# A change to a kernel

A Trainium2 kernel in raw Bass. Each change is traced through the code before it is run; then its result is given, and at the end why.

## The inputs

From the reference program:

~~~python
D_MODEL = 1024
BATCH = 1
SEQ = 1024
DEPTH = 1
CHUNK = 64
Q_BLOCK = 128
SB_HEAD_DIM = 64
SB_HEADS = (D_MODEL // 2) // SB_HEAD_DIM
SB_WIDTH = SB_HEADS * SB_HEAD_DIM
GLA_HEADS = 4
GLA_DV = (D_MODEL // 2) // GLA_HEADS
GLA_DK = GLA_DV // 2
GLA_VWIDTH = GLA_HEADS * GLA_DV
GLA_KWIDTH = GLA_HEADS * GLA_DK
GLA_GATE_RANK = 16
GLA_TAU = 16.0
MIX_WIDTH = SB_WIDTH + GLA_VWIDTH
D_FF = 2816
CONV_WIDTH = 3
N_MOD = 6
EPS = 1e-6
IN_SPLITS = (SB_WIDTH, SB_WIDTH, SB_WIDTH,
             GLA_KWIDTH, GLA_KWIDTH, GLA_VWIDTH,
             GLA_VWIDTH, GLA_GATE_RANK)
IN_WIDTH = sum(IN_SPLITS)
HEAD_DIM = 64
SWA_HEADS = 8
SWA_KV_HEADS = 2
SWA_WINDOW = 128
DSA_HEADS = 8
DSA_KV_RANK = 128
IDX_HEADS = 8
IDX_DIM = 64
IDX_TOPK_MAX = 256
DSA_QBLOCK = 128
REL_BUCKETS = 32
REL_MAX_DIST = 128
N_SELF_HEADS = SWA_HEADS + DSA_HEADS
MEM_LEN = 256
MEM_HEADS = 4
MEM_HEAD_DIM = D_MODEL // MEM_HEADS
D_FF_2 = 4 * D_MODEL
DN_ALPHA = (2.0 * DEPTH) ** 0.25
LN_EPS = 1e-5
def setup_inputs(seed=0):
    out = dict(first_inputs(seed))
    for name, value in second_inputs(seed + 1).items():
        if name != "x":
            out[name + "_2"] = value
    return out
def setup_inputs(seed=0):
    import zlib
    import numpy as np
    out = dict(_drawn_inputs(seed))
    spreads = {}
    factors = {'g_gla_out': 6.221,
     'g_norm2': 3.825,
     'b_conv': 7.446,
     'ln_emb_b_2': 4.741,
     'b_in_2': 8.0,
     'swa_sinks_2': 59.432,
     'dsa_kv_norm_g_2': 8.0,
     'idx_k_ln_g_2': 8.0,
     'idx_k_ln_b_2': 8.0,
     'b_o_2': 6.518,
     'ln1_b_2': 5.226,
     'xa_bq_2': 64.0,
     'xa_bkv_2': 8.0,
     'xa_bo_2': 6.676,
     'ln2_b_2': 5.478,
     'b_up_2': 8.0,
     'b_down_2': 8.0,
     'ln3_b_2': 5.589}
    for name, (base, spread) in spreads.items():
        noise = np.random.default_rng([zlib.crc32(name.encode()), seed]).standard_normal(out[name].shape)
        drawn = base * np.exp(spread * noise) if base else spread * noise
        out[name] = __import__('jax').numpy.asarray(drawn.astype(out[name].dtype))
    for name, factor in factors.items():
        out[name] = (out[name] * factor).astype(out[name].dtype)
    return out
~~~

## The kernel

This version passes the check below. Parts that the changes do not touch are left out, as marked.

~~~python
from contextlib import ExitStack
import numpy as np
import concourse.bass as bass
from concourse import mybir
from concourse.alu_op_type import AluOpType as ALU
F = mybir.dt.float32
R = mybir.dt.float32r
U32 = mybir.dt.uint32
I32 = mybir.dt.int32
BF = mybir.dt.bfloat16
ACT = mybir.ActivationFunctionType
AX = mybir.AxisListType.X
ds = bass.ds
P = 128
S = 1024
D = 1024
NT = S // P
KT = D // P
CW = 256
NEG = -1e30
EPS = 1e-6
LN_EPS = 1e-5
ALPHA = 2.0 ** 0.25
# ... lines 24 to 29 stand in the diff
SWA_HEADS, SWA_GROUP = 8, 4
DSA_HEADS, DC = 8, 128
TOPK = 256
BUCKETS, MAX_DIST = 32, 128
MEM, MEM_HEADS, MEM_HD = 256, 4, 256
BAND = 384
class Kernel:
    def __init__(self, nc, ctx, dram):
# ... lines 38 to 40 left out
        self.bank = [self.psum[:, 512 * b:512 * b + 512] for b in range(8)]
        self.x = self.sb(ctx, "residual", [P, NT, D])
        self.ident = self.sb(ctx, "ident", [P, P])
        self.w_raw = [self.sb(ctx, f"w_raw{s}", [P, KT * CW]) for s in range(2)]
        self.w_hi = [self.sb(ctx, f"w_hi{s}", [P, KT * CW], R) for s in range(2)]
        self.w_lo = [self.sb(ctx, f"w_lo{s}", [P, KT * CW], R) for s in range(2)]
        names = ("w_loaded", "w_hi_done", "w_ready", "lin_mm", "lin_evac", "lin_stored")
        self.wsem = {n: [self.sem(f"{n}{s}") for s in range(2)] for n in names}
# ... lines 49 to 51 left out
    def sb(self, ctx, name, shape, dt=F):
        self.named[name] = self.named.get(name, 0) + 1
        if self.named[name] > 1:
            name = f"{name}_{self.named[name]}"
        return ctx.enter_context(self.nc.sbuf_tensor(name, shape, dt))
    def sem(self, name):
        handle = self.nc.alloc_semaphore(name=name)
        self.used_sems.append(handle)
        return handle
    def free_sems(self):
        self.nc.clear_and_free_semaphores(self.used_sems)
        self.nc.all_engine_barrier()
        self.used_sems = []
    def is_dram(self, ap):
        return len(ap.shape) == 1
    def scratch(self, name, shape):
        return self.nc.dram_tensor(name, shape, F, kind="Internal").ap()
def rows(ap, n=P):
    return ap.rearrange("(a n) -> a n", a=1).broadcast_to([n, ap.shape[0]])
def looped(e, n, body, peel=1):
# ... lines 72 to 83 left out
        def _(pool):
            pool.memset(k.ident[:, :], 0.0).then_inc(made, 1)
            pool.wait_ge(made, 1)
            pool.affine_select(out=k.ident[:, :], in_=k.ident[:, :], compare_op=ALU.not_equal,
                               fill=1.0, base=0, pattern=[[-1, P]], channel_multiplier=1).then_inc(made, 1)
            pool.wait_ge(made, 2)
# ... lines 90 to 94 left out
        def _(sp):
            for i in range(NT):
                sp.dma_start(k.x[:, i, :], k.dram["x"][i * P:(i + 1) * P, :]).then_inc(x_in, 16)
            sp.wait_ge(x_in, 16 * NT)
def modulation(k, mod):
    nc, d = k.nc, k.dram
    n = 6 * D // CW
    with ExitStack() as c:
# ... lines 103 to 109 left out
        loaded = [k.sem(f"ada_loaded{s}") for s in range(NS)]
        used = [k.sem(f"ada_used{s}") for s in range(NS)]
        evac = [k.sem(f"ada_evac{s}") for s in range(NS)]
        with nc.Block() as block:
            @block.sync
            def _(sp):
                sp.dma_start(ccol[:, :], d["c"]).then_inc(c_in, 16)
                sp.dma_start(mod[:, :], rows(d["b_ada"])).then_inc(b_in, 16)
                def body(i):
                    for s in range(NS):
                        sp.wait_ge(used[s], i)
                        sp.dma_start(w[s][:, :], d["w_ada"][i * NS + s, :, :]).then_inc(loaded[s], 16)
                looped(sp, n // NS, body)
            @block.gpsimd
            def _(pool):
                pool.memset(ones[:, :], 1.0).then_inc(ones_made, 1)
            @block.scalar
            def _(act):
                act.wait_ge(c_in, 16)
                act.activation(csig[:, :], ccol[:, :], ACT.Silu).then_inc(silu, 1)
            @block.tensor
            def _(pe):
                pe.wait_ge(bc, KT)
                def body(i):
# ... lines 134 to 142 left out
            def _(dve):
                dve.wait_ge(silu, 1)
                dve.wait_ge(ones_made, 1)
                for t in range(KT):
                    dve.tensor_scalar(cb[:, t, :], ones[:, :], csig[:, t:t + 1], None, ALU.mult).then_inc(bc, 1)
                dve.wait_ge(b_in, 16)
                def body(i):
                    for s in range(NS):
                        dve.wait_ge(used[s], i + 1)
                        m = mod[:, ds((i * NS + s) * CW, CW)]
                        dve.tensor_tensor(m, k.bank[s][:, 0:CW], m, ALU.add).then_inc(evac[s], 1)
# ... lines 154 to 159 left out
                dve.wait_ge(bc, KT + 4)
def turn(k, name, src, hh, hl, n_tiles=NT, ahead=None):
    nc = k.nc
    NB = 4
    with ExitStack() as c:
        y = [k.sb(c, f"{name}_y{s}", [P, D]) for s in range(NB)]
        loaded = [k.sem(f"{name}_loaded{s}") for s in range(NB)]
        turned, hi, lo = (k.sem(f"{name}_{x}") for x in ("turned", "hi", "lo"))
        with nc.Block() as block:
            @block.sync
            def _(sp):
                for i in range(n_tiles):
                    if i >= NB:
                        sp.wait_ge(turned, 2 * (i - NB + 1))
                    sp.dma_start(y[i % NB][:, :], src[i * P:(i + 1) * P, :]).then_inc(loaded[i % NB], 16)
                if ahead:
                    ahead.early(sp, "load", 2)
            @block.gpsimd
            def _(pool):
                if ahead:
                    ahead.early(pool, "lo", 2)
            @block.tensor
            def _(pe):
                for n in range(2 * n_tiles):
                    i, half = n // 2, n % 2
# ... lines 185 to 193 left out
            def _(act):
                if ahead:
                    ahead.early(act, "hi", min(1, ahead.early_done["load"]))
                for n in range(2 * n_tiles):
                    i, half = n // 2, n % 2
# ... lines 199 to 204 left out
            def _(dve):
                for n in range(2 * n_tiles):
                    i, half = n // 2, n % 2
                    dst = (slice(None), slice(half * 4, half * 4 + 4), slice(i * P, (i + 1) * P))
# ... lines 209 to 212 left out
def norm(k, name, kind, gain, shift, hh=None, hl=None, out=None, ahead=None):
# ... lines 214 to 223 left out
        sem = lambda x: k.sem(f"{name}_{x}")
# ... lines 225 to 236 left out
        stored = [sem(f"stored{s}") for s in range(NB)] if out is not None else None
        turned, hi, lo = (sem(x) for x in ("turned", "hi", "lo")) if hh is not None else (None,) * 3
# ... lines 239 to 346 left out
    def __init__(self, k, w, n, kind, hh=None, hl=None, width=CW, tokens=S):
        self.k, self.w, self.n, self.kind, self.hh, self.hl = k, w, n, kind, hh, hl
        self.width, self.tokens = width, tokens
# ... lines 350 to 354 left out
        self.s0 = k.next_slot
# ... lines 356 to 362 left out
    def at(self, name, s, count):
        return self.k.wsem[name][s], self.base[name][s] + count
# ... lines 365 to 371 left out
    def early(self, e, what, upto):
        for c in range(self.early_done[what], min(upto, self.n)):
            {"load": self.load, "hi": self.hi, "lo": self.lo}[what](e, c, 0, c ^ self.s0)
        self.early_done[what] = max(self.early_done[what], min(upto, self.n))
    def own(self, what, c):
        return not isinstance(c, int) or c >= self.early_done[what]
    def load(self, sp, c, i, s):
        if not self.own("load", c):
            return
        sp.wait_ge(*self.at("w_ready", s, i))
        sp.dma_start(self.k.w_raw[s][:, 0:KT * self.width], self.w[c, :, :]).then_inc(self.k.wsem["w_loaded"][s], 16)
# ... lines 383 to 389 left out
           .then_inc(self.k.wsem["w_hi_done"][s], 1)
# ... lines 391 to 397 left out
            .then_inc(self.k.wsem["w_ready"][s], 1)
    def split_hi(self, act):
        self.chunks(act, lambda c, i, s: self.hi(act, c, i, s))
    def split_lo(self, pool):
        self.chunks(pool, lambda c, i, s: self.lo(pool, c, i, s))
# ... lines 403 to 430 left out
                mm.then_inc(k.wsem["lin_mm"][s], 1)
        self.chunks(pe, step)
def project(k, name, lin, dst, bias=None, ahead=None):
    nc = k.nc
    n, kind, width = lin.n, lin.kind, lin.width
    with ExitStack() as c:
        stage = [k.sb(c, f"{name}_stage{s}", [P, 8 * width]) for s in range(2)]
        bias_in = k.sem(f"{name}_bias_in")
        stored = [k.sem(f"{name}_stored{s}") for s in range(2)]
# ... lines 440 to 476 left out
            def _(act):
                lin.split_hi(act)
                if ahead:
                    ahead.early(act, "hi", 1)
            @block.gpsimd
            def _(pool):
                lin.split_lo(pool)
                if ahead:
                    ahead.early(pool, "lo", 1)
            @block.tensor
            def _(pe):
                lin.products(pe)
# ... lines 489 to 502 left out
                            e.then_inc(k.wsem["lin_evac"][s], 1)
                        elif bias is None:
                            dve.tensor_copy(stage[s][:, 2 * b * width:2 * (b + 1) * width],
                                            lin.out(s, b)[:, 0:2 * width]).then_inc(k.wsem["lin_evac"][s], 1)
# ... lines 507 to 511 left out
                            e.then_inc(k.wsem["lin_evac"][s], 1)
# ... lines 513 to 518 left out
def project_residual(k, name, lin, gate=None, bias=None, ahead=None):
# ... lines 520 to 526 left out
            def _(sp):
                if bias is not None:
                    sp.dma_start(brow[:, :], rows(bias)).then_inc(bias_in, 16)
                lin.chunks(sp, lambda c, i, s: lin.load(sp, c, i, s))
                if ahead:
                    ahead.early(sp, "load", 2)
            @block.scalar
            def _(act):
                lin.split_hi(act)
                if ahead:
                    ahead.early(act, "hi", 1)
            @block.gpsimd
            def _(pool):
                lin.split_lo(pool)
                if ahead:
                    ahead.early(pool, "lo", 1)
            @block.tensor
            def _(pe):
                lin.products(pe)
# ... lines 546 to 562 left out
                        e.then_inc(k.wsem["lin_evac"][s], 1)
# ... lines 564 to 575 left out
    def at(self, name, s, count):
        return self.k.wsem[name][s], self.base[name][s] + count
    def early(self, e, what, upto):
        for s in range(self.early_done[what], upto):
            if what == "load":
                self.load(e, s, 0, self.first[s])
            else:
                {"hi": self.split_hi, "lo": self.split_lo}[what](e, s, 0)
        self.early_done[what] = max(self.early_done[what], upto)
    def own(self, what, s, use):
        return not isinstance(use, int) or use > 0 or s >= self.early_done[what]
    def load(self, sp, s, use, src):
        if self.own("load", s, use):
            sp.wait_ge(*self.at("w_ready", s, use))
            sp.dma_start(self.k.w_raw[s][:, :], src).then_inc(self.k.wsem["w_loaded"][s], 16)
    def split_hi(self, act, s, use):
        if self.own("hi", s, use):
            act.wait_ge(*self.at("w_loaded", s, 16 * use + 16))
            if isinstance(use, int) and use == 0:
                act.wait_ge(*self.at("lin_mm", s, 0))
            act.activation(self.k.w_hi[s][:, :], self.k.w_raw[s][:, :], ACT.Copy)\
               .then_inc(self.k.wsem["w_hi_done"][s], 1)
    def split_lo(self, pool, s, use):
        if self.own("lo", s, use):
            pool.wait_ge(*self.at("w_hi_done", s, use + 1))
            pool.tensor_tensor(self.k.w_lo[s][:, :], self.k.w_raw[s][:, :], self.k.w_hi[s][:, :].bitcast(F),
                               ALU.subtract).then_inc(self.k.wsem["w_ready"][s], 1)
def up_products(k, pe, hh, hl, mm):
    for f in range(2):
        for half in range(2):
# ... lines 606 to 614 left out
    tile, half = out // 2, out % 2
# ... lines 616 to 622 left out
def ffn_conv(k, wt, w_up, w_down, conv, hh, hl, gate):
# ... lines 624 to 626 left out
    with ExitStack() as c:
        sem = lambda n: k.sem("ffn1_" + n)
# ... lines 629 to 634 left out
        conv_in, padded, up_mm, up_out, conved, silued, prod, mult, a_hi_done, a_lo_done, dn_mm, dn_out, gated = (
            sem(n) for n in ("conv_in", "padded", "up_mm", "up_out", "conved", "silued", "prod", "mult",
                             "a_hi", "a_lo", "dn_mm", "dn_out", "gated"))
        with nc.Block() as block:
# ... lines 639 to 644 left out
                def body(j):
                    g = j + 1
                    wt.load(sp, 0, 2 * g, w_up[2 * g, :, :])
                    wt.load(sp, 0, 2 * g + 1, w_up[2 * g + 1, :, :])
                    wt.load(sp, 1, g, w_down[g, :, :])
# ... lines 650 to 670 left out
                def body(j):
                    g = j + 2
                    up(2 * g)
                    down(g - 1, range(8))
                    up(2 * g + 1)
                    down(g - 1, range(8, 16))
# ... lines 677 to 754 left out
            def _(dve):
                dve.wait_ge(conv_in, 16)
                dve.wait_ge(padded, 2)
                def conv_steps(n, s, first):
# ... lines 759 to 773 left out
                    dve.tensor_tensor(u[s][:, 0, :], u[s][:, 0, :], u[s][:, 1, :], ALU.mult).then_inc(mult, 1)
                def add_down(g, outs):
                    for o in outs:
                        tile, half = o // 2, o % 2
                        cols = slice(half * 512, half * 512 + 512)
# ... lines 779 to 786 left out
                def body(j):
                    g = j + 1
                    add_down(g - 1, range(8))
                    conv_steps(2 * g, 0, False)
                    add_down(g - 1, range(8, 16))
                    conv_steps(2 * g + 1, 1, False)
# ... lines 793 to 795 left out
def ffn_squared_relu(k, wt, w_up, w_down, b_up, b_down, hh, hl):
    nc = k.nc
    G = F2C
    with ExitStack() as c:
        sem = lambda n: k.sem("ffn2_" + n)
# ... lines 801 to 807 left out
        with nc.Block() as block:
            @block.sync
            def _(sp):
                sp.dma_start(bu[:, :], b_up).then_inc(bias_in, 16)
                sp.dma_start(brow[:, :], rows(b_down)).then_inc(bias_in, 16)
                def body(g):
                    wt.load(sp, 0, g, w_up[g, :, :])
                    wt.load(sp, 1, g, w_down[g, :, :])
                looped(sp, G, body)
            @block.tensor
            def _(pe):
                def up(g):
                    pe.wait_ge(*wt.at("w_ready", 0, g + 1))
                    pe.wait_ge(up_out, 4 * g)
                    up_products(k, pe, hh, hl, up_mm)
                def down(g):
                    pe.wait_ge(*wt.at("w_ready", 1, g + 1))
# ... lines 825 to 833 left out
                def body(j):
                    up(j + 2)
                    down(j + 1)
# ... lines 837 to 854 left out
            def _(pool):
                def group(g, more):
# ... lines 857 to 860 left out
                    pool.tensor_tensor(a_lo[:, :, :], r[:, :, :], a_hi[:, :, :].bitcast(F),
                                       ALU.subtract).then_inc(a_lo_done, 1)
# ... lines 863 to 866 left out
            def _(dve):
                dve.wait_ge(bias_in, 32)
                scaled_residual(k, dve, brow[:, :], scaled)
                def square(g):
                    dve.wait_ge(a_lo_done, g)
                    for b in range(4):
                        dve.wait_ge(up_mm, 4 * g + b + 1)
                        dve.tensor_scalar(r[:, b // 2, (b % 2) * 512:(b % 2) * 512 + 512], k.bank[b][:, :],
                                          bu[:, ds(2 * g + b // 2, 1)], 0.0, ALU.add, ALU.max).then_inc(up_out, 1)
                    dve.wait_ge(up_out, 4 * g + 4)
                    dve.tensor_tensor(r[:, :, :], r[:, :, :], r[:, :, :], ALU.mult).then_inc(squared, 1)
# ... lines 878 to 883 left out
                def body(j):
                    square(j + 1)
                    add_down(j)
# ... lines 887 to 889 left out
def pipelined(e, bodies, per, stages):
    deepest = max(lag for lag, _ in stages)
    for m in range(per):
        for lag, stage in stages:
            if m >= lag:
                stage(m - lag, m - lag, 0)
    def body(b):
        for m in range(per):
            for lag, stage in stages:
                pos = (m - lag) % per
                stage((b + 1) * per + m - lag, pos, b + 1 if m >= lag else b)
    looped(e, bodies - 1, body, peel=0)
    for m in range(deepest):
        for lag, stage in stages:
            if m < lag:
                stage(bodies * per + m - lag, (m - lag) % per, bodies - 1)
# ... lines 906 to 912 stand in the diff
        q = [k.sb(c, f"sb_q{s}", [HD, S]) for s in range(2)]
        kk = [k.sb(c, f"sb_k{s}", [HD, S]) for s in range(2)]
        vv = [k.sb(c, f"sb_v{s}", [P, NT, HD]) for s in range(2)]
        soft = [k.sb(c, f"sb_soft{s}", [P, S]) for s in range(2)]
        wgt = [k.sb(c, f"sb_wgt{s}", [P, S]) for s in range(2)]
        wT = [k.sb(c, f"sb_wT{s}", [P, NT, P]) for s in range(2)]
# ... lines 919 to 925 stand in the diff
        stored = [sem(f"stored{s}") for s in range(2)]
        z_done, step_a, soft_done, plus, masked, summed, diff, cut, w_done, turned, wT_done, pv, out = (
            sem(n) for n in ("z", "act_step", "soft", "plus", "masked", "summed", "diff", "cut", "w",
                             "turned", "wT", "pv", "out"))
# ... lines 930 to 935 stand in the diff
                def load(j, s):
                    h = 2 * j + s
                    reached(sp, out, NT * (h - 1))
                    sp.dma_start(q[s][:, :], qkT[ds(h * HD, HD), :]).then_inc(loaded[s], 16)
                    sp.dma_start(kk[s][:, :], qkT[ds(SB_HEADS * HD + h * HD, HD), :]).then_inc(loaded[s], 16)
                    sp.dma_start(vv[s][:, :, :], v[:, ds(h * HD, HD)].rearrange("(i p) d -> p i d", p=P))\
                      .then_inc(loaded[s], 16)
                def store(j, s):
# ... lines 944 to 962 stand in the diff
                pool.memset(limit[:, :], 0.0).then_inc(made, 1)
                pool.memset(eighth[:, :], HD ** -0.5).then_inc(made, 1)
# ... lines 965 to 968 left out
                pool.wait_ge(made, 5)
                def scale_q(n, pos, j):
# ... lines 971 to 984 stand in the diff
                    s, i = pos // NT, pos % NT
                    L = (i + 1) * P
# ... lines 987 to 994 left out
                def turn_w(n, pos, j):
# ... lines 996 to 998 left out
                    for b in range(i + 1):
                        mm = pe.transpose(k.bank[4 + b // 4][:, (b % 4) * P:(b % 4 + 1) * P],
                                          wgt[par(pos)][:, b * P:(b + 1) * P], k.ident[:, :])
                    mm.then_inc(turned, 1)
# ... lines 1003 to 1014 stand in the diff
                def softplus_part(n, pos, j):
                    L = (pos % NT + 1) * P
                    e = soft[par(pos)][:, 0:L]
# ... lines 1018 to 1024 left out
                def weights(n, pos, j):
                    L = (pos % NT + 1) * P
                    act.wait_ge(cut, n + 1)
                    act.activation(wgt[par(pos)][:, 0:L], wgt[par(pos)][:, 0:L], ACT.Exp).then_inc(w_done, 1)
                def copy_turned(n, pos, j):
                    i = pos % NT
                    act.wait_ge(turned, n + 1)
                    reached(act, pv, n - 1)
# ... lines 1033 to 1039 stand in the diff
                def suffix(n, pos, j):
                    i = pos % NT
                    L = (i + 1) * P
# ... lines 1043 to 1049 left out
                    dve.tensor_tensor(w[:, L - P:L], w[:, L - P:L], keep[:, :], ALU.mult).then_inc(masked, 1)
# ... lines 1051 to 1054 left out
                    dve.tensor_tensor(w[:, 0:L], zs(pos, 0, L), w[:, 0:L], ALU.subtract).then_inc(diff, 1)
                def output(n, pos, j):
                    s, i = pos // NT, pos % NT
# ... lines 1058 to 1065 stand in the diff
    NC = S // CHUNK
    with ExitStack() as c:
        sem = lambda n: k.sem("gla_" + n)
# ... lines 1069 to 1071 left out
        gg = k.sb(c, "gla_gate", [P, NT, VW])
# ... lines 1073 to 1094 left out
        stored = [sem(f"stored{s}") for s in range(2)]
# ... lines 1096 to 1098 left out
        with nc.Block() as block:
            @block.sync
            def _(sp):
                sp.dma_start(f[:, :, :], gf.rearrange("(i p) n -> p i n", p=P)).then_inc(in_f, 16)
                sp.wait_ge(made, 2)
                sp.dma_start(wfg[0:RANK, :], w_fg).then_inc(in_w, 16)
                sp.dma_start(wfg[RANK:RANK + 1, :], b_fg.rearrange("(a n) -> a n", a=1)).then_inc(in_w, 16)
# ... lines 1106 to 1113 left out
                for i in range(NT):
                    sp.wait_ge(o_done, 4 * (i + 1))
                    sp.dma_start(mix[i * P:(i + 1) * P, :], o[i % 2][:, :]).then_inc(stored[i % 2], 16)
# ... lines 1117 to 1119 left out
            def _(pool):
# ... lines 1121 to 1134 left out
                for i in range(NT):
                    pool.wait_ge(in_g, 32)
                    pool.wait_ge(silued, i + 1)
                    pool.tensor_tensor(gg[:, i, :], gg[:, i, :], grow[:, :], ALU.mult).then_inc(gated, 1)
            @block.tensor
            def _(pe):
                pe.wait_ge(in_f, 16)
                for i in range(NT):
                    reached(pe, f_copied, i)
                    pe.transpose(TURN[0:RANK, 0:P], f[:, i, :], k.ident[:, :]).then_inc(f_turned, 1)
                pe.wait_ge(in_w, 32)
                pe.wait_ge(made, 9)
                for i in range(NT):
# ... lines 1148 to 1153 left out
                    pe.matmul(SUF[:, 0:KW], later[:, :], la[i % 2][:, :], start=True, stop=True)\
                      .then_inc(suffix, 1)
# ... lines 1156 to 1178 left out
            def _(act):
                act.preload_act_table_set("natural_log_exp_and_others")
                for i in range(NT):
# ... lines 1182 to 1189 left out
                    act.wait_ge(suffix, i + 1)
# ... lines 1191 to 1196 left out
                for i in range(NT):
                    act.activation(gg[:, i, :], gg[:, i, :], ACT.Silu).then_inc(silued, 1)
                for i in range(NT):
                    act.wait_ge(outp, i + 1)
                    for h in range(GLA_HEADS):
                        n = i * GLA_HEADS + h
                        reached(act, sq, n)
                        act.activation(junk[:, :], head_out(i, h), ACT.Square,
                                       scale=DK ** -0.5, accum_out=ss[:, n:n + 1]).then_inc(sq, 1)
# ... lines 1206 to 1209 left out
            def _(dve):
# ... lines 1211 to 1238 left out
                for i in range(NT):
# ... lines 1240 to 1247 left out
                    for h in range(GLA_HEADS):
                        cols = slice(h * DV, (h + 1) * DV)
# ... lines 1250 to 1269 left out
        sem = lambda n: k.sem("bias_" + n)
# ... lines 1271 to 1274 left out
        row = [k.sb(c, f"bias_row{s}", [P, BAND]) for s in range(2)]
        made, loaded, widened, mm, out = (sem(n) for n in ("made", "loaded", "widened", "mm", "out"))
        stored = [sem(f"stored{s}") for s in range(2)]
        with nc.Block() as block:
            @block.gpsimd
            def _(pool):
                pool.memset(rel[:, :], NEG).then_inc(made, 1)
                pool.memset(ones[:, :], 1.0).then_inc(made, 1)
# ... lines 1283 to 1293 left out
            def _(pe):
                for g in range(H):
                    pe.wait_ge(widened, g + 1)
                    reached(pe, out, g - 1)
                    pe.matmul(k.bank[g % 2][:, 0:BAND], wide[:, g, :], hot[:, g // SWA_HEADS, :],
                              start=True, stop=True).then_inc(mm, 1)
# ... lines 1300 to 1314 left out
        sem = lambda n: k.sem("swa_" + n)
        q = [k.sb(c, f"swa_q{s}", [HD, S]) for s in range(2)]
        kk = [k.sb(c, f"swa_k{s}", [HD, S]) for s in range(2)]
        vv = k.sb(c, "swa_v", [P, NT, 2 * HD])
# ... lines 1319 to 1325 left out
        loaded = [sem(f"loaded{s}") for s in range(2)]
        stored = [sem(f"stored{s}") for s in range(2)]
        z_done, logit, maxed, shifted, p_done, e_done, added, rden, turned, pT_done, pv, out = (
            sem(n) for n in ("z", "logit", "max", "shift", "p", "esink", "added", "rden", "turned", "pT", "pv", "out"))
        bodies, per = SWA_GROUP, 2 * NT
# ... lines 1331 to 1340 left out
                def load(j, s):
                    reached(sp, out, NT * (2 * j + s - 1))
                    h = j + SWA_GROUP * s
                    sp.dma_start(q[s][:, :], qT[ds(h * HD, HD), :]).then_inc(loaded[s], 16)
                    sp.dma_start(band[s][:, :], bands(h)).then_inc(loaded[s], 16)
                def store(j, s):
                    sp.wait_ge(out, NT * (2 * j + s + 1))
                    sp.dma_start(mix[:, ds((j + SWA_GROUP * s) * HD, HD)].rearrange("(i p) d -> p i d", p=P),
                                 o[s][:, :, :]).then_inc(stored[s], 16)
                load(0, 0)
                load(0, 1)
                def body(j):
                    for s in range(2):
                        load(j + 1, s)
                        store(j, s)
# ... lines 1356 to 1446 left out
        sem = lambda n: k.sem("prep_" + n)
# ... lines 1448 to 1458 left out
        loaded, made, turned, sq, stats, aggr, std, rstd, scaled, cn_done, ik_steps, cT_mm, ikT_mm, copied = (
            sem(n) for n in ("loaded", "eps_made", "turned", "sq", "stats", "aggr", "std", "rstd", "scaled",
                             "cn", "ik_steps", "cT_mm", "ikT_mm", "copied"))
        with nc.Block() as block:
            @block.sync
            def _(sp):
                sp.dma_start(raw[:, :], cbT).then_inc(loaded, 16)
                sp.dma_start(ik[:, :, :], ik_dram.rearrange("(i p) n -> p i n", p=P)).then_inc(loaded, 16)
                sp.dma_start(iw[:, :, :], iw_dram.rearrange("(i p) n -> p i n", p=P)).then_inc(loaded, 16)
                sp.dma_start(gc[:, :], rows(d["kv_g"])).then_inc(loaded, 16)
                sp.dma_start(gi[:, :], rows(d["ik_g"])).then_inc(loaded, 16)
                sp.dma_start(bi[:, :], rows(d["ik_b"])).then_inc(loaded, 16)
            @block.gpsimd
            def _(pool):
                pool.memset(eps[:, :], LN_EPS).then_inc(made, 1)
# ... lines 1474 to 1533 left out
def index_scores(k, iqT, ikT, iw, score, ahead=None):
    nc = k.nc
    with ExitStack() as c:
        sem = lambda n: k.sem("idx_" + n)
        q = [k.sb(c, f"idx_q{s}", [HD, S]) for s in range(2)]
        r = [k.sb(c, f"idx_r{s}", [P, S]) for s in range(2)]
        loaded = [sem(f"loaded{s}") for s in range(2)]
        zeroed, z_done, r_done, added, masked = (sem(n) for n in ("zeroed", "z", "relu", "added", "masked"))
        bodies, per = DSA_HEADS // 2, 2 * NT
# ... lines 1543 to 1546 left out
                def load(j, s):
                    reached(sp, r_done, NT * (2 * j + s - 1))
                    sp.dma_start(q[s][:, :], iqT[ds((2 * j + s) * HD, HD), :]).then_inc(loaded[s], 16)
# ... lines 1550 to 1609 left out
        sem = lambda x: k.sem("top_" + x)
# ... lines 1611 to 1621 left out
        stage = [k.sb(c, f"top_stage{j}", [P, S]) for j in range(2)]
# ... lines 1623 to 1627 left out
        stored = [sem(f"stored{j}") for j in range(2)]
# ... lines 1629 to 1633 left out
        for lin in (lin_k, lin_v):
# ... lines 1635 to 1644 left out
                def load(m):
                    if m < len(steps):
                        lin, ch, i, sl = steps[m]
                        lin.load(sp, ch, i, sl)
# ... lines 1649 to 1675 left out
            def _(pe):
                lin_q.products(pe)
                pe.wait_ge(mem_lo, 2)
                for j in range(2):
                    pe.wait_ge(*lin_q.at("lin_evac", j, lin_q.banks * lin_q.uses[j]))
                lin_k.products(pe)
                lin_v.products(pe)
# ... lines 1683 to 1685 left out
                def hi(m):
                    if m < len(steps):
                        steps[m][0].hi(act, *steps[m][1:])
# ... lines 1689 to 1698 left out
                               .then_inc(k.wsem["lin_evac"][sl], 1)
# ... lines 1700 to 1705 left out
                        a.then_inc(k.wsem["lin_evac"][sl], 1)
# ... lines 1707 to 1815 left out
def sparse_attention(k, qbT, w_uk, w_uv, cn, cT, mask, bands, rel_last, mix, ahead=None):
    nc = k.nc
    with ExitStack() as c:
        sem = lambda n: k.sem("dsa_" + n)
# ... lines 1820 to 1831 left out
        loaded = [sem(f"loaded{s}") for s in range(2)]
        stored = [sem(f"stored{s}") for s in range(2)]
# ... lines 1834 to 1836 left out
        bodies, per = DSA_HEADS // 2, 2 * NT
        zs = lambda pos, lo, hi: k.psum[:, 1024 * (pos % 2) + lo:1024 * (pos % 2) + hi]
        col = lambda name, pos: st[name][:, pos:pos + 1]
        with nc.Block() as block:
# ... lines 1841 to 1850 left out
                def store(j, s):
                    h = 2 * j + s
                    sp.wait_ge(out, NT * (h + 1))
                    sp.dma_start(mix[:, ds(h * HD, HD)].rearrange("(i p) d -> p i d", p=P), o[s][:, :, :])\
                      .then_inc(stored[s], 16)
                load(0, 0)
                load(0, 1)
                def body(j):
                    for s in range(2):
                        load(j + 1, s)
                        store(j, s)
# ... lines 1862 to 1869 left out
            def _(pe):
# ... lines 1871 to 1904 left out
                def values(n, pos, j):
# ... lines 1906 to 1912 left out
            def _(act):
                def scale_q(n, pos, j):
# ... lines 1915 to 1919 left out
                def weights(n, pos, j):
# ... lines 1921 to 1924 left out
                def copy_turned(n, pos, j):
# ... lines 1926 to 1933 left out
            def _(dve):
# ... lines 1935 to 1959 left out
                def output(n, pos, j):
# ... lines 1961 to 1973 left out
def memory_attention(k, qT, kT_dram, v_dram, mix, ahead=None):
    nc = k.nc
    KF = MEM_HD // P
    with ExitStack() as c:
        sem = lambda n: k.sem("xa_" + n)
# ... lines 1979 to 1986 left out
        loaded = [sem(f"loaded{s}") for s in range(2)]
        stored = [sem(f"stored{s}") for s in range(2)]
# ... lines 1989 to 1991 left out
        N = MEM_HEADS * NT
        with nc.Block() as block:
# ... lines 1994 to 2012 left out
            def _(pe):
                def scores(n, pos, j):
# ... lines 2015 to 2028 left out
                def values(n, pos, j):
# ... lines 2030 to 2039 left out
            def _(act):
                def weights(n, pos, j):
# ... lines 2042 to 2045 left out
                def copy_turned(n, pos, j):
# ... lines 2047 to 2052 left out
            def _(dve):
# ... lines 2054 to 2059 left out
                def output(n, pos, j):
# ... lines 2061 to 2066 left out
                    dve.tensor_scalar(o[h % 2][:, i, :], k.bank[4 + n % 2][:, 0:MEM_HD], col("rden", n), None,
                                      ALU.mult).then_inc(out, 1)
                pipelined(dve, 1, N, [(0, maximum), (3, output)])
def build(nc, d, out):
# ... lines 2071 to 2078 stand in the diff
        mkT = k.scratch("mkT", [D, MEM])
        mv = k.scratch("mv", [MEM, D])
        mix = k.scratch("mix", [S, D])
        bands = k.scratch("bands", [SWA_HEADS + DSA_HEADS, P, BAND])
        def halves(c, n=S):
# ... lines 2084 to 2115 stand in the diff
            load_rows(k, mod2[2, :], g2)
            hh, hl = halves(c)
            norm(k, "n2", "rms", mod2[1, :], mod2[0, :], hh, hl, ahead=ffn)
            ffn_conv(k, ffn, d["w_up"], d["w_down"], d["conv"], hh, hl, g2)
        with ExitStack() as c:
# ... lines 2121 to 2123 left out
            with ExitStack() as c2:
                hh, hl = halves(c2)
                lin_T1 = Linear(k, d["w_in2_T1"], 3, "T", hh, hl)
                lin_N = Linear(k, d["w_in2_N"], 1, "N", hh, hl, width=200)
# ... lines 2128 to 2133 left out
                k.free_sems()
# ... lines 2135 to 2142 left out
            k.free_sems()
# ... lines 2144 to 2149 left out
        k.free_sems()
# ... lines 2151 to 2158 left out
        with ExitStack() as c:
            lin_xo = Linear(k, d["xa_wo"], D // CW, "N")
            ffn = Slots(k, (F2C, F2C), d["w_up2"], d["w_down2"])
            memory_attention(k, xqT, mkT, mv, mix, ahead=lin_xo)
        k.free_sems()
        with ExitStack() as c:
            lin_xo.hh, lin_xo.hl = hh, hl = halves(c)
            turn(k, "t4", mix, hh, hl, ahead=lin_xo)
            project_residual(k, "out3", lin_xo, bias=d["xa_bo"], ahead=ffn)
# ... lines 2168 to 2196 stand in the diff
        @block.sync
        def _(sp):
            sp.dma_start(tile[:, :], rows(src)).then_inc(loaded, 16)
            sp.wait_ge(loaded, 16)
def chunked(w, width=CW):
    n = w.shape[1] // width
    return np.ascontiguousarray(w.reshape(KT, P, n, width).transpose(2, 1, 0, 3)).reshape(n, P, KT * width)
# ... lines 2204 to 2207 left out
def laid_out(i):
    i = {name: np.asarray(a) for name, a in i.items()}
    w = i["w_in"][0]
    q, kk, v, gq, gk, gv, gg, gf = np.split(w, np.cumsum([512, 512, 512, 256, 256, 512, 512]), axis=1)
# ... lines 2212 to 2214 left out
    bqa, bka, bva, bqb, bcb, biq, bik, biw = np.split(i["b_in_2"][0], cuts)
    up = i["w_up"][0].reshape(D, 2, NF1, P).transpose(0, 2, 1, 3).reshape(D, 2 * NF1 * P)
    conv = np.concatenate([i["w_conv"][0], i["b_conv"]], 0).reshape(4, 2, NF1, P)
# ... lines 2218 to 2225 stand in the diff
        "memT": np.ascontiguousarray(i["mem_2"][0].reshape(MEM, KT, P).transpose(2, 1, 0)).reshape(P, KT * MEM), "ln_emb_g": i["ln_emb_g_2"], "ln_emb_b": i["ln_emb_b_2"],
        "w_in2_T1": chunked(np.concatenate([iq, cb, ka], 1)), "b_in2_T1": columns(np.concatenate([biq, bcb, bka])),
        "w_in2_T2": chunked(np.concatenate([qa, qb], 1)), "b_in2_T2": columns(np.concatenate([bqa, bqb])),
# ... lines 2229 to 2252 left out
~~~

## The check

Each version is built for the chip and then run in the instruction-level simulator with its race detector on. The run must end, and the outputs must be finite and agree with the reference within bounds. A version can fail by a data race, a semaphore race, a deadlock, NaN or inf, wrong values, a read of memory that it has not written, or a refusal by the build. The simulator fills memory that was never written with NaN and refuses most reads of bytes that still belong to an earlier tile.

## Change 1, to the kernel above

~~~diff
--- before.py
+++ after.py
@@ -24,6 +24,7 @@
 SB_HEADS, HD = 8, 64
 GLA_HEADS, DK, DV, CHUNK = 4, 64, 128, 64
 RANK = 16
+GLA_IN = GLA_HEADS * (DK + 2 * DV) + RANK
 GATE_TAU = 16.0
 NF1 = 2816 // P
 F2C = 4096 // CW
@@ -906,7 +907,7 @@
 def reached(e, sem, value):
     if not isinstance(value, int) or value > 0:
         e.wait_ge(sem, value)
-def stick_breaking(k, qkT, v, mix, ahead=None):
+def stick_breaking(k, qkT, v, mix, lin, lin_dst):
     nc = k.nc
     with ExitStack() as c:
         sem = lambda n: k.sem("sb_" + n)
@@ -919,7 +920,10 @@
         o = [k.sb(c, f"sb_o{s}", [P, NT, HD]) for s in range(2)]
         keep = k.sb(c, "sb_keep", [P, P])
         limit = k.sb(c, "sb_limit", [P, P])
-        eighth = k.sb(c, "sb_eighth", [HD, S])
+        eighth = k.sb(c, "sb_eighth", [HD, P])
+        LW = lin.width
+        stage = [k.sb(c, f"sb_stage{s}", [P, NT // 2, LW]) for s in range(2)]
+        lin_stored = [sem(f"lin_stored{s}") for s in range(2)]
         made = sem("keep_made")
         loaded = [sem(f"loaded{s}") for s in range(2)]
         scaled_q = [sem(f"scaled_q{s}") for s in range(2)]
@@ -930,6 +934,9 @@
         bodies, per = SB_HEADS // 2, 2 * NT
         zs = lambda n, lo, hi: k.psum[:, 1024 * (n % 2) + lo:1024 * (n % 2) + hi]
         par = lambda pos: pos % 2
+        assert lin.n == 2 * bodies
+        LATE = 4
+        slot = lambda pos: (pos // NT) ^ lin.s0
         with nc.Block() as block:
             @block.sync
             def _(sp):
@@ -944,19 +951,35 @@
                     sp.wait_ge(out, 8 * (2 * j + s + 1))
                     sp.dma_start(mix[:, ds((2 * j + s) * HD, HD)].rearrange("(i p) d -> p i d", p=P),
                                  o[s][:, :, :]).then_inc(stored[s], 16)
+                def store_lin(j, half):
+                    sl, use = (half // 2) ^ lin.s0, 4 * j + 2 * (half % 2) + 2
+                    sp.wait_ge(*lin.at("lin_evac", sl, use))
+                    sp.dma_start(lin_dst[(half % 2) * 512:(half % 2) * 512 + 512, ds((2 * j + half // 2) * LW, LW)]
+                                 .rearrange("(i p) n -> p i n", p=P), stage[half % 2][:, :, :])\
+                      .then_inc(lin_stored[half % 2], 16)
                 load(0, 0)
                 load(0, 1)
-                def body(j):
-                    for s in range(2):
-                        load(j + 1, s)
-                        store(j, s)
+                for s in range(2):
+                    lin.load(sp, s, 0, s ^ lin.s0)
+                def body(j, more=True):
+                    store_lin(j, 0)
+                    if more:
+                        lin.load(sp, 2 * j + 2, j + 1, lin.s0)
+                    if more:
+                        load(j + 1, 0)
+                    store_lin(j, 1)
+                    store(j, 0)
+                    store_lin(j, 2)
+                    if more:
+                        lin.load(sp, 2 * j + 3, j + 1, 1 ^ lin.s0)
+                        load(j + 1, 1)
+                    store_lin(j, 3)
+                    store(j, 1)
                 looped(sp, bodies - 1, body)
-                if ahead:
-                    ahead.early(sp, "load", 2)
-                for s in range(2):
-                    store(bodies - 1, s)
+                body(bodies - 1, more=False)
                 for s in range(2):
                     sp.wait_ge(stored[s], 16 * bodies)
+                    sp.wait_ge(lin_stored[s], 16 * lin.n)
             @block.gpsimd
             def _(pool):
                 pool.memset(keep[:, :], 1.0).then_inc(made, 1)
@@ -971,14 +994,24 @@
                     if pos % NT == 0:
                         s = pos // NT
                         pool.wait_ge(loaded[s], 48 * (j + 1))
-                        pool.tensor_tensor(q[s][:, :], q[s][:, :], eighth[:, :], ALU.mult)\
+                        pool.tensor_tensor(q[s][:, :], q[s][:, :], eighth[:, 0:1].broadcast_to([HD, S]), ALU.mult)\
                             .then_inc(scaled_q[s], 1)
                 def cut_diagonal(n, pos, j):
                     i = pos % NT
                     blk = wgt[par(pos)][:, i * P:(i + 1) * P]
                     pool.wait_ge(diff, n + 1)
                     pool.tensor_tensor(blk, blk, limit[:, :], ALU.add).then_inc(cut, 1)
-                pipelined(pool, bodies, per, [(0, scale_q), (1, cut_diagonal)])
+                def split_lo(n, pos, j):
+                    part, sl = pos % NT, slot(pos)
+                    if part < 4:
+                        if part == 0:
+                            pool.wait_ge(*lin.at("w_hi_done", sl, j + 1))
+                        cols = slice(part * KT * LW // 4, (part + 1) * KT * LW // 4)
+                        lo = pool.tensor_tensor(k.w_lo[sl][:, cols], k.w_raw[sl][:, cols],
+                                                k.w_hi[sl][:, cols].bitcast(F), ALU.subtract)
+                        if part == 3:
+                            lo.then_inc(k.wsem["w_ready"][sl], 1)
+                pipelined(pool, bodies, per, [(0, scale_q), (1, cut_diagonal), (0, split_lo)])
             @block.tensor
             def _(pe):
                 def scores(n, pos, j):
@@ -1003,12 +1036,27 @@
                 def values(n, pos, j):
                     s, i = pos // NT, pos % NT
                     pe.wait_ge(wT_done, n + 1)
-                    reached(pe, out, n - 1)
+                    reached(pe, out, n)
                     for b in range(i + 1):
-                        mm = pe.matmul(k.bank[6 + par(pos)][:, 0:HD], wT[par(pos)][:, b, :], vv[s][:, b, :],
+                        mm = pe.matmul(k.bank[6][:, 0:HD], wT[par(pos)][:, b, :], vv[s][:, b, :],
                                        start=b == 0, stop=b == i)
                     mm.then_inc(pv, 1)
-                pipelined(pe, bodies, per, [(0, scores), (2, turn_w), (3, values)])
+                def project_tile(n, pos, j):
+                    tile, sl = pos % NT, slot(pos)
+                    if tile == 0:
+                        pe.wait_ge(*lin.at("w_ready", sl, j + 1))
+                    if tile % 2 == 0:
+                        before = (sl, 4 * j + tile // 2) if tile else (sl ^ 1, 4 * j + (4 if pos else 0))
+                        pe.wait_ge(*lin.at("lin_evac", *before))
+                    for t in range(KT):
+                        for p in range(3):
+                            mm = pe.matmul(k.bank[7][:, (tile % 2) * LW:(tile % 2 + 1) * LW],
+                                           (lin.hh, lin.hh, lin.hl)[p][:, t, tile * P:(tile + 1) * P],
+                                           (k.w_hi[sl], k.w_lo[sl], k.w_hi[sl])[p][:, t * LW:(t + 1) * LW],
+                                           start=t == 0 and p == 0, stop=t == KT - 1 and p == 2)
+                    if tile % 2:
+                        mm.then_inc(k.wsem["lin_mm"][sl], 1)
+                pipelined(pe, bodies, per, [(0, scores), (2, turn_w), (LATE, project_tile), (3, values)])
             @block.scalar
             def _(act):
                 act.preload_act_table_set("natural_log_exp_and_others")
@@ -1033,7 +1081,10 @@
                     act.activation(wT[par(pos)][:, 0:i + 1, :],
                                    k.psum[:, 2048:2048 + (i + 1) * P].rearrange("p (a b) -> p a b", b=P),
                                    ACT.Copy).then_inc(wT_done, 1)
-                pipelined(act, bodies, per, [(0, softplus_part), (1, weights), (2, copy_turned)])
+                def split_hi(n, pos, j):
+                    if pos % NT == 0:
+                        lin.hi(act, 2 * j + pos // NT, j, slot(pos))
+                pipelined(act, bodies, per, [(0, split_hi), (0, softplus_part), (1, weights), (2, copy_turned)])
             @block.vector
             def _(dve):
                 dve.wait_ge(made, 5)
@@ -1058,8 +1109,17 @@
                     dve.wait_ge(pv, n + 1)
                     if i == 0:
                         dve.wait_ge(stored[s], 16 * j)
-                    dve.tensor_copy(o[s][:, i, :], k.bank[6 + par(pos)][:, 0:HD]).then_inc(out, 1)
-                pipelined(dve, bodies, per, [(0, suffix), (3, output)])
+                    dve.tensor_copy(o[s][:, i, :], k.bank[6][:, 0:HD]).then_inc(out, 1)
+                def stage_lin(n, pos, j):
+                    tile, sl, half = pos % NT, slot(pos), pos % NT // 4
+                    if tile % 2:
+                        dve.wait_ge(*lin.at("lin_mm", sl, 4 * j + tile // 2 + 1))
+                        if tile % 4 == 1:
+                            reached(dve, lin_stored[half], 16 * (2 * j + pos // NT))
+                        dve.tensor_copy(stage[half][:, tile % 4 - 1:tile % 4 + 1, :],
+                                        k.bank[7][:, 0:2 * LW].rearrange("p (i n) -> p i n", i=2))\
+                           .then_inc(k.wsem["lin_evac"][sl], 1)
+                pipelined(dve, bodies, per, [(0, suffix), (3, output), (LATE + 1, stage_lin)])
 def gla(k, gqT, pn, gf, w_fg, b_fg, g_out, mix, ahead=None):
     nc = k.nc
     KW, VW = GLA_HEADS * DK, GLA_HEADS * DV
@@ -2071,8 +2131,8 @@
     with ExitStack() as ctx:
         k = Kernel(nc, ctx, d)
         p1T = k.scratch("p1T", [1280, S])
-        p1N = k.scratch("p1N", [S, 1792])
-        p1F = k.scratch("p1F", [S, RANK])
+        p1V = k.scratch("p1V", [S, 512])
+        p1G = k.scratch("p1G", [S, GLA_IN])
         p2T = k.scratch("p2T", [1792, S])
         p2N = k.scratch("p2N", [S, 200])
         xqT = k.scratch("xqT", [D, S])
@@ -2084,32 +2144,33 @@
             return (k.sb(c, "h_hi", [P, KT, n], R), k.sb(c, "h_lo", [P, KT, n], R))
         setup(k)
         load_x(k)
+        mod2 = k.scratch("mod2", [3, D])
         with ExitStack() as c:
-            mod = k.sb(c, "mod", [P, 6 * D])
-            modulation(k, mod)
-            shift1, scale1, gate1, shift2, scale2, gate2 = (mod[:, j * D:(j + 1) * D] for j in range(6))
-            gain_rows(k, (("g_norm1", scale1), ("g_norm2", scale2)))
+            gate1 = k.sb(c, "gate1", [P, D])
             with ExitStack() as c2:
                 hh, hl = halves(c2)
                 lin_T = Linear(k, d["w_in_T"], 5, "T", hh, hl)
-                lin_N = Linear(k, d["w_in_N"], 7, "N", hh, hl)
-                lin_F = Linear(k, d["w_in_F"], 1, "N", hh, hl, width=RANK)
-                norm(k, "n1", "rms", scale1, shift1, hh, hl, ahead=lin_T)
-                project(k, "in1T", lin_T, p1T, ahead=lin_N)
-                project(k, "in1N", lin_N, p1N, ahead=lin_F)
-                project(k, "in1F", lin_F, p1F)
-            k.free_sems()
-            stick_breaking(k, p1T[0:1024, :], p1N[:, 0:512], mix[:, 0:512])
+                lin_V = Linear(k, d["w_in_V"], 2, "N", hh, hl)
+                lin_G = Linear(k, d["w_in_G"], SB_HEADS, "N", hh, hl, width=GLA_IN // SB_HEADS)
+                with ExitStack() as c3:
+                    mod = k.sb(c3, "mod", [P, 6 * D])
+                    modulation(k, mod)
+                    shift1, scale1, gate1_row, shift2, scale2, gate2 = (mod[:, j * D:(j + 1) * D] for j in range(6))
+                    gain_rows(k, (("g_norm1", scale1), ("g_norm2", scale2)), gate1_row, gate1,
+                              ((shift2, mod2[0, :]), (scale2, mod2[1, :]), (gate2, mod2[2, :])))
+                    norm(k, "n1", "rms", scale1, shift1, hh, hl, ahead=lin_T)
+                project(k, "in1T", lin_T, p1T, ahead=lin_V)
+                project(k, "in1V", lin_V, p1V)
+                k.free_sems()
+                stick_breaking(k, p1T[0:1024, :], p1V, mix[:, 0:512], lin_G, p1G)
             lin_out = Linear(k, d["w_out"], D // CW, "N")
             ffn = Slots(k, (NF1, NF1 // 2), d["w_up"], d["w_down"])
-            gla(k, p1T[1024:1280, :], p1N[:, 512:1792], p1F, d["w_fg2"], d["b_fg2"], d["g_gla_out"],
-                mix[:, 512:1024], ahead=lin_out)
+            gla(k, p1T[1024:1280, :], p1G[:, 0:GLA_IN - RANK], p1G[:, GLA_IN - RANK:GLA_IN], d["w_fg2"], d["b_fg2"],
+                d["g_gla_out"], mix[:, 512:1024], ahead=lin_out)
             with ExitStack() as c2:
                 lin_out.hh, lin_out.hl = hh, hl = halves(c2)
                 turn(k, "t1", mix, hh, hl, ahead=lin_out)
-                project_residual(k, "out1", lin_out, gate=gate1, ahead=ffn)
-            mod2 = k.scratch("mod2", [3, D])
-            save_rows(k, ((shift2, mod2[0, :]), (scale2, mod2[1, :]), (gate2, mod2[2, :])))
+                project_residual(k, "out1", lin_out, gate=gate1[:, :], ahead=ffn)
         k.free_sems()
         with ExitStack() as c:
             g2 = k.sb(c, "gate2", [P, D])
@@ -2168,29 +2229,26 @@
             norm(k, "n6", "ln", d["ln2_g"], d["ln2_b"], hh, hl, ahead=ffn)
             ffn_squared_relu(k, ffn, d["w_up2"], d["w_down2"], d["b_up2"], d["b_down2"], hh, hl)
         norm(k, "n7", "ln", d["ln3_g"], d["ln3_b"], out=out)
-def gain_rows(k, pairs):
+def gain_rows(k, pairs, gate_row, gate, saved):
     with ExitStack() as c:
         g = [k.sb(c, "gain_row", [P, D]) for _ in pairs]
-        loaded, done = k.sem("gain_in"), k.sem("gain_done")
+        loaded, done, stored = k.sem("gain_in"), k.sem("gain_done"), k.sem("rows_stored")
         with k.nc.Block() as block:
             @block.sync
             def _(sp):
                 for (name, _), t in zip(pairs, g):
                     sp.dma_start(t[:, :], rows(k.dram[name])).then_inc(loaded, 16)
+                sp.wait_ge(done, len(pairs))
+                for row, dst in saved:
+                    sp.dma_start(dst.rearrange("(a n) -> a n", a=1), row[0:1, :]).then_inc(stored, 16)
+                sp.wait_ge(stored, 16 * len(saved))
             @block.vector
             def _(dve):
                 dve.wait_ge(loaded, 16 * len(pairs))
                 for (_, row), t in zip(pairs, g):
                     dve.tensor_tensor(row, row, t[:, :], ALU.mult).then_inc(done, 1)
-                dve.wait_ge(done, len(pairs))
-def save_rows(k, pairs):
-    stored = k.sem("rows_stored")
-    with k.nc.Block() as block:
-        @block.sync
-        def _(sp):
-            for row, dst in pairs:
-                sp.dma_start(dst.rearrange("(a n) -> a n", a=1), row[0:1, :]).then_inc(stored, 16)
-            sp.wait_ge(stored, 16 * len(pairs))
+                dve.tensor_copy(gate[:, :], gate_row).then_inc(done, 1)
+                dve.wait_ge(done, len(pairs) + 1)
 def load_rows(k, src, tile):
     loaded = k.sem("rows_loaded")
     with k.nc.Block() as block:
@@ -2218,8 +2276,8 @@
     return {
         "x": i["x"][0], "c": columns(i["c"][0]), "w_ada": chunked(i["w_ada"][0]), "b_ada": i["b_ada"][0],
         "g_norm1": i["g_norm1"][0], "g_norm2": i["g_norm2"][0],
-        "w_in_T": chunked(np.concatenate([q, kk, gq], 1)), "w_in_N": chunked(np.concatenate([v, gk, gv, gg], 1)),
-        "w_in_F": chunked(gf, RANK), "w_fg2": i["w_fg2"][0], "b_fg2": i["b_fg2"][0],
+        "w_in_T": chunked(np.concatenate([q, kk, gq], 1)), "w_in_V": chunked(v),
+        "w_in_G": chunked(np.concatenate([gk, gv, gg, gf], 1), GLA_IN // SB_HEADS), "w_fg2": i["w_fg2"][0], "b_fg2": i["b_fg2"][0],
         "g_gla_out": i["g_gla_out"][0], "w_out": chunked(i["w_out"][0]), "w_up": chunked(up),
         "conv": np.ascontiguousarray(conv.transpose(3, 2, 1, 0)), "w_down": row_chunked(i["w_down"][0]),
         "g_final": i["g_final"],
~~~

### Trace

1. Inventory, in diff order.
   - `GLA_IN` = 4*(64+256)+16 = 1296, so lin_G's width is 162.
   - `stick_breaking` takes `lin` and `lin_dst`. `eighth` shrinks to [64,128]. Two `stage` tiles [128,4,162] and two `lin_stored` semaphores appear.
   - SP: weight loads, `store_lin`, a reordered body and new final waits.
   - Pool: a broadcast `eighth` operand, and `split_lo` in quarters.
   - PE: `values` moves wholly to bank 6; `project_tile` writes bank 7 at lag 4.
   - ACT: `split_hi`. DVE: output reads bank 6; `stage_lin` reads bank 7 at lag 5.
   - `build`: p1V/p1G scratch, `gate1` tile, halves opened before modulation, `save_rows` folded into `gain_rows`.
   - Host: the w_in_N and w_in_F weights become w_in_V and w_in_G.

2. Shapes. KT*162 = 1296 columns fit w_raw's 2048, and a quarter is 324 columns, exact. In bank 7, two tiles take 324 fp32 of 512, one bank. The odd tile's `start` clears the bits of the whole bank, but the even tile's group is already closed, and the Trainium skill's PSUM page says only bits are cleared, not data. The even tile's sum stays. p1G columns are 8*162 = 1296 in order gk, gv, gg, gf, and the slices `0:GLA_IN - RANK` and the last 16 agree with `laid_out`.

3. Space in `stick_breaking`, bytes per partition from the printed allocations:
   - x 32768, ident 512, weights 49152, halves 65536, gate1 4096: 152064.
   - q and kk 16384, vv 4096, soft/wgt/wT 24576, o 4096: 201216.
   - keep and limit 1024, eighth 512, stage 2*2592 = 5184: 207936.
   
   The limit is about 208 KiB, which leaves about 4,900. During modulation the halves, gate1 and mod now coexist: 147968+4096+24576 = 176640, plus NS weight tiles. NS and those allocations are left out, so that total cannot be formed.

4. `gain_rows`. SP waits `done` >= 2. DVE's two multiplies increment first and second, the gate copy third. Is scale2 final when it is stored? Its multiply is the second increment, so yes. shift2 and gate2 are final after modulation's block. DVE's copy into `gate` touches a separate tile, and its completion is waited by `dve.wait_ge(done, len(pairs) + 1)`.

5. Pool operand `eighth[:, 0:1].broadcast_to([HD, S])`: a zero-step SBUF read, with both inputs in SBUF. The memset still fills it, and `pool.wait_ge(made, 5)` still covers it. `split_lo` parts 0 to 3 run on disjoint columns, and only part 3 increments `w_ready`. Each core serves its own partitions in order, and the Trainium skill's GPSIMD page states that completion of an instruction requires all cores; a core reaches part 3 after its own share of parts 0 to 2. That covers the increment as far as the page describes it.

6. Evacuation counts for bank 7. For j=0, pos 0: `(sl ^ 1, 0)`, nothing to await. Tile 2: `(sl, 1)`. Tiles 4 and 6: 2 and 3. pos 8 waits `(sl ^ 1, 4)`, the previous chunk's four pairs. For j=1, pos 0 waits the other slot at 4. For j=3, pos 8 waits 16 in the first slot. The numbers protect bank 7 correctly. The question left is whether the awaited `stage_lin` can be reached while PE stands there.

7. Queue order from `pipelined`: for each m, stages run in list order.
   - PE at m: scores(m), turn_w(m-2), project_tile(m-4), values(m-3).
   - DVE at m: suffix(m), output(m-3), stage_lin(m-5).
   
   First trips. m=4: PE runs project_tile(0), which waits w_ready and zero counts, then values(1). DVE runs output(1) after pv 2. m=5: project_tile(1) is odd, so it has no evac wait and increments lin_mm; then values(2). DVE output(2) gets pv 3, and stage_lin(0) is an even tile and does nothing.

8. m=6. PE reaches project_tile(2): `if tile % 2 == 0` gives before = (sl, 4*0+1), so PE waits lin_evac for base+1. That increment belongs to stage_lin(1), the first odd tile, which DVE runs at m = 1+5 = 6. Before it in DVE's list stands output(3), with `dve.wait_ge(pv, n + 1)`, so pv >= 4. The fourth pv increment is values(3), at PE's m=6, listed after project_tile(2). PE therefore waits for stage_lin(1), DVE waits at output(3) for values(3), and values(3) sits behind PE's wait.

9. Can anything else break the cycle? pv is incremented only by `values`, once per n, so after m=5 it holds 3. During this block lin_evac of this slot is incremented only by `stage_lin`. The base expression is left out, but `at` adds it to the count, and `stage_lin` and SP use the same accounting; with base as the starting value, base+1 is not yet met. DVE's queue is in order, so stage_lin(1) cannot overtake output(3). A wait in PE's stream stops the later matmuls as well; only LDWEIGHTS are pulled ahead, and values(3)'s matmul must execute to increment.

10. Does PE reach project_tile(2) at all? w_ready for chunk 0 comes from SP load, ACT split_hi(0) and Pool split_lo parts 0 to 3. The parts run at Pool m=0..3, where cut_diagonal(m-1) needs diff from DVE suffix(0..2), which needs scores and softplus. They complete before m=6. `values` waits `reached(pe, out, n)`: values(2) needs out 2 from output(1), already issued by DVE at m=4. So PE arrives. If some earlier wait held instead, the run would stop there too.

11. SP order. `store_lin(0, 0)` waits for evac 2, which never comes, so SP stays blocked as a consequence. The `load(j+1, 0)` guard on `out` is likewise never reached. In `stage_lin`, stage[half] reuse waits `lin_stored[half]` at 16*(2j+s), matching one store per chunk and half.

12. Weighing. The modulation space is an open point that hidden lines decide. The PE/DVE cycle is fixed by printed list orders and holds on every schedule: the evac wait precedes `values` on PE, while `output` precedes `stage_lin` on DVE. Nothing printed fails earlier. The forecast is a deadlock in `stick_breaking` at pipeline step 6, on the first body.

Verdict before the run: it deadlocks (chance of passing: 4 in 100).

### Result

The version deadlocked.

~~~text
DeadlockException: Deadlock detected!
simulate(): machine quiescent with 54 timeline(s) still parked — deadlock:
  core 0 I-1670: parked on SemWait { wait: SyncWait { sync_type: semaphore, id: 109, ant_name: Some("lin_evac1"), wait_mode: sem_ge_imm, wait_value: Some(14), wait_reg: None }, receive_overhead_ns: 0 }
  core 0 I-1873: parked on SemWait { wait: SyncWait { sync_type: semaphore, id: 127, ant_name: Some("sb_diff"), wait_mode: sem_ge_imm, wait_value: Some(8), wait_reg: None }, receive_overhead_ns: 35 }
  core 0 I-2094: parked on SemWait { wait: SyncWait { sync_type: semaphore, id: 109, ant_name: Some("lin_evac1"), wait_mode: sem_ge_imm, wait_value: Some(13), wait_reg: None }, receive_overhead_ns: 29 }
[cut]
~~~

## Trying a fix

Step 8 found this cycle. With likely base 12, `lin_evac1` 13 is PE's wait in `project_tile(2)` and 14 is `store_lin(0, 0)`; `sb_diff` 8 is Pool's `cut_diagonal(7)`. The message is cut before DVE's `pv` wait. PE must issue `values` before `project_tile`.

~~~diff
--- before.py
+++ after.py
@@ -1057,5 +1057,5 @@
                     if tile % 2:
                         mm.then_inc(k.wsem["lin_mm"][sl], 1)
-                pipelined(pe, bodies, per, [(0, scores), (2, turn_w), (LATE, project_tile), (3, values)])
+                pipelined(pe, bodies, per, [(0, scores), (2, turn_w), (3, values), (LATE, project_tile)])
             @block.scalar
             def _(act):
~~~

At step m, `values(m-3)` now precedes the wait for `stage_lin(m-5)`, so `output(m-3)` can pass and DVE reaches that evacuation. `values(m-3)` itself needs only the output of step m-1. Counts, banks and space stay unchanged. SP's stores and loads trace through the body boundaries without a cycle. The left-out count in `lin.hi`, and the quarters of `split_lo` sharing one increment, remain risks that the deadlock may have hidden. Chance of passing: 85 in 100.

The patched version passed the check.

The run confirms that the cycle is gone and that no hidden fault fails the check; the patched version was not run on a chip. The patch cures the fault. It gives up the projection matmuls that stood ahead of the waits in `values`. "PE must issue" is too strong: listing `stage_lin` before `output` on DVE would also do. "Needs only the output" is false: `pe.wait_ge(wT_done, n + 1)` stands too. The lines that set the base are left out. The base 12 is read from the message: PE's wait and `store_lin(0, 0)` stand at base + 1 and base + 2, and `sb_diff` 8 fits a DVE that stopped at step 6, after `suffix(6)`.

## Why change 1 failed

The rule is that a wait holds back everything behind it in its engine's stream. It comes from the printed wait order plus the Trainium skill's TensorE page: the VectorE queue is strict FIFO, and matmuls run in program order. Before the change, PE waited on DVE's `output` only for earlier tiles, and no `stage_lin` stood behind `output`. A chip would hang too (not run).

The trace in hindsight. The forecast was right, and by the real cause. Step 8 decided it: "PE therefore waits for stage_lin(1), DVE waits at output(3) for values(3)". The deciding counts hold on recounting: step 6's 1, 2 and 3 for the first chunk and step 9's `pv` of 3. Step 11 rightly took SP's block as a consequence. Step 9 left the `lin_evac` base open. The modulation space left open in step 3 is settled for the builder: the failing version reached simulation, and the patched version has the same allocations. The trace named no second fault, and the run of the patched version showed none.

To carry over. When a stage is added to software-pipelined queues, write out each engine's stage order for a single step. Check that no engine waits for work that another engine has queued behind a wait for something the first engine issues only after its own wait. Here that work was the evacuation of bank 7, queued on DVE behind the wait for `values(3)`.
